# Forgetting attention and gated mixing for one prompt and eight decode rows

A Trainium2 kernel in Tile, and a series of changes to it. Each change is traced through the code, then its result is given.

The first phase normalises the 2048 prompt rows and the eight sample rows, multiplies them by the input weights in eight units, and stages queries, keys, values, gates and sample projections in DRAM tiles. The second phase runs eight attention heads: `merge` interleaves `values` of one head, `maxima` of the next, the filler projections of `fgen` and the paged decode attention of `dgen`. PE keeps the written order, and Python code paces it with an estimated clock: `later` queues a callback, `pump` issues those that are due, and `avq` delays the value matmuls by three tiles. Tiles come from tagged pools, with 10 `wk` slots, 11 `med` slots for `s4` and a few PSUM banks, and semaphores are derived from tile accesses. A last phase applies the output weights and the residual.

## The inputs

The reference program's inputs, by name, type and shape:

~~~text
x_prompt: float32 [1, 2048, 1024]
x_sample: float32 [8, 1, 1024]
cache_k: float32 [1, 40, 128, 8, 64]
cache_v: float32 [1, 40, 128, 8, 64]
cache_logf: float32 [1, 40, 128, 8]
page_table: int32 [8, 4]
g_norm: float32 [1, 1024]
w_in: float32 [1, 1024, 3592]
b_f: float32 [1, 8]
g_q: float32 [1, 64]
g_k: float32 [1, 64]
g_v: float32 [1, 512]
w_s: float32 [1, 4, 128, 128]
b_s: float32 [1, 4, 128]
w_out: float32 [1, 1024, 1024]
~~~

## The kernel

This version passes the check below. Parts that the changes do not touch are left out, as marked.

~~~python
from contextlib import ExitStack
import concourse.bass as bass
import concourse.tile as tile
from concourse import bass_utils, mybir
from concourse.masks import make_identity
from concourse._compat import with_exitstack
F32 = mybir.dt.float32
F32R = mybir.dt.float32r
BF16 = mybir.dt.bfloat16
I32 = mybir.dt.int32
AF = mybir.ActivationFunctionType
ALU = mybir.AluOpType
AX = mybir.AxisListType
PSUM = bass.MemoryType.PSUM
DRAM = bass.MemoryType.DRAM
P = 128
SEQ = 2048
D = 1024
KT = D // P
NT = SEQ // P
NH = 8
HD = 64
NG = 4
EPS = 1e-6
SCALE = HD ** -0.5
BIG = 1e30
DB = 8
NPG = 4
D_IN = 3592
OQ, OK, OV, OF = 0, 512, 1024, 1536
OZA, OU, OGV, OZC = 1544, 2056, 2568, 3080
NCP = 2
FILL = 0.42
LAG = 4600.0
AVLAG = 3
WK = 10
FGAP = 3000.0
NSC = 3
NTP = 2
NAV = 2
KB0 = (0, 4, 12, 24)
QCS = (0, 1, 2, 3)
POOLSUM = (1, 3)
MLEAD = 1.5
MOFF = 0.2
ACLAG = 4000.0
DEC = 7
@with_exitstack
def hymba_step(ctx, tc, x_prompt, x_sample, cache_k, cache_v, cache_logf, page_table, g_norm, w_in,
               b_f, g_q, g_k, g_v, w_s, b_s, w_out,
               y_prompt, y_sample, k_prompt, v_prompt, logf_prompt,
               k_sample, v_sample, logf_sample, gv_sample):
    nc = tc.nc
    n_phys = cache_k.shape[1]
    x = x_prompt[0]
    xs = x_sample.rearrange("b s d -> (b s) d")
# ... lines 57 to 66 left out
    gvs_out = gv_sample[0].rearrange("b s g c -> (b s) (g c)")
    ck = cache_k[0].rearrange("n p h d -> n p (h d)")
    cv = cache_v[0].rearrange("n p h d -> n p (h d)")
    clf = cache_logf[0]
    const = ctx.enter_context(tc.tile_pool(name="const", bufs=1))
    big = ctx.enter_context(tc.tile_pool(name="big", bufs=16))
    med = ctx.enter_context(tc.tile_pool(name="med", bufs=11))
    wk = ctx.enter_context(tc.tile_pool(name="wk", bufs=WK))
    sm = ctx.enter_context(tc.tile_pool(name="sm", bufs=12))
    dr = ctx.enter_context(tc.tile_pool(name="dr", bufs=1, space=DRAM))
    cnt = [0]
    def tname(t):
        cnt[0] += 1
        return f"{t}_{cnt[0]}"
    def s8(dt=F32, t="s8"):
        return big.tile([P, 2048], dt, tag="s8", name=tname(t))
    def s4(dt=F32, t="s4"):
        return med.tile([P, D], dt, tag="s4", name=tname(t))
    def raw2():
        return med.tile([P, 512], F32, tag="raw", bufs=3, name=tname("raw"))
    def s2(dt=F32, t="s2"):
        return wk.tile([P, 512], dt, tag="t2", name=tname(t))
    def small(n):
        return sm.tile([P, 8], F32, tag="sm", name=tname("sm"))[:, :n]
    pool_of = {}
    def bank(tag, n=512):
        pool, bufs = pool_of[tag]
        return pool.tile([P, n], F32, tag=tag, bufs=bufs, name=tname(tag))
    class Pe:
        clock = 0.0
        waiting = []
        given = 0
    def pe(ns):
        Pe.clock += ns
    def later(ns, fn):
        Pe.given += 1
        Pe.waiting.append((Pe.clock + ns, Pe.given, fn))
        Pe.waiting.sort(key=lambda w_: w_[:2])
    def pump(all_=False):
        while Pe.waiting and (all_ or Pe.waiting[0][0] <= Pe.clock):
            Pe.waiting.pop(0)[2]()
    def mm(out, lhsT, rhs, start, stop, ns):
        nc.tensor.matmul(out, lhsT, rhs, start=start, stop=stop)
        pe(ns)
    def transpose(out, in_, idn):
        nc.tensor.transpose(out, in_, idn)
        pe(109)
    ctx.enter_context(tc.manual_schedule(engines={mybir.EngineType.PE}))
    ident = const.tile([P, P], F32, name="ident")
    make_identity(nc, ident)
    identb = const.tile([P, P], BF16, name="identb")
    nc.vector.tensor_copy(identb, ident)
    maskf = s2(t="maskf")[:, :P]
    nc.gpsimd.memset(maskf, 0.0)
    nc.gpsimd.affine_select(maskf, maskf, pattern=[[-1, P]], compare_op=ALU.is_ge, fill=BIG,
                            base=0, channel_multiplier=1)
    maskb = const.tile([P, 2, P], BF16, name="maskb")
# ... lines 124 to 129 left out
    mhalf = const.tile([P, 8], F32, name="mhalf")
    nc.gpsimd.memset(mhalf, -0.5)
    zero1 = const.tile([P, 1], F32, name="zero1")
    nc.gpsimd.memset(zero1, 0.0)
    pt_sb = const.tile([1, DB * NPG], I32, name="pt_sb")
    nc.gpsimd.dma_start(pt_sb, page_table.rearrange("b n -> (b n)").unsqueeze(0))
    gT = const.tile([P, KT], F32, name="gT")
    nc.scalar.dma_start(gT, g_norm[0].rearrange("(k p) -> p k", p=P), allow_slow_non_contiguous=True)
    gqk = const.tile([P, 2, HD], F32, name="gqk")
# ... lines 139 to 141 left out
    bfb = const.tile([P, NH], F32, name="bfb")
    nc.gpsimd.dma_start(bfb, b_f[0].partition_broadcast(P))
    gvT = const.tile([P, NG], F32, name="gvT")
    nc.gpsimd.dma_start(gvT, g_v[0].rearrange("(g c) -> c g", g=NG), allow_slow_non_contiguous=True)
    bsb = const.tile([P, NG, P], F32, name="bsb")
    nc.gpsimd.dma_start(bsb.rearrange("p g t -> p (g t)"),
                        b_s[0].rearrange("g t -> (g t)").partition_broadcast(P))
    w00 = const.tile([DB, NG], F32, name="w00")
    nc.gpsimd.dma_start(w00, w_s[0][:, 0, 0].partition_broadcast(DB), allow_slow_non_contiguous=True)
    fz_all = const.tile([P, NT, NH], F32, name="fz_all")
    last = const.tile([NH, 4], F32, name="last")
    kbias = const.tile([P, NH, 40], F32, name="kbias")
    qref = const.tile([P, NH, 4], F32, name="qref")
    wst = s4(F32R, "wst").rearrange("s (g t) -> s g t", g=NG)
    hTs = const.tile([P, KT, 40], F32R, name="hTs")
    qk_hi = dr.tile([2 * 512, SEQ], F32, name="qk_hi")
    qk_lo = dr.tile([2 * 512, SEQ], F32, name="qk_lo")
    v_st = dr.tile([SEQ, NH, P], F32, name="v_st")
    mixT = dr.tile([512, SEQ], F32, name="mixT")
    mT = dr.tile([512, SEQ], F32, name="mT")
    zT = dr.tile([512, SEQ], F32, name="zT")
    aT = dr.tile([2, 512, SEQ], F32, name="aT")
    cT = dr.tile([NH, SEQ], F32, name="cT")
    rT = dr.tile([NH, SEQ], F32, name="rT")
    p_s = dr.tile([DB, D_IN], F32, name="p_s")
    q_s = dr.tile([DB, 512], F32, name="q_s")
    ones_d = dr.tile([2, SEQ], F32, name="ones_d")
    mrow = dr.tile([NH, 2, SEQ], F32, name="mrow")
    lastd = dr.tile([NH, 4], F32, name="lastd")
    tiny = dr.tile([3, DB, NH], F32, name="tiny")
    def rstd_of(ss, n, rows, inv_n):
        r = small(n)[:rows]
        nc.gpsimd.tensor_scalar(r, ss, inv_n, EPS, op0=ALU.mult, op1=ALU.add)
        nc.gpsimd.tensor_tensor(r, r, mhalf[:rows, :n], op=ALU.pow)
        return r
    def split(hi, lo, src, eng):
        if eng == "act":
            nc.scalar.copy(hi, src)
        else:
            nc.gpsimd.tensor_scalar(hi, src, 1.0, 0.0, op0=ALU.mult, op1=ALU.add)
        nc.vector.tensor_tensor(lo, src, hi.bitcast(F32), op=ALU.subtract)
    def split_weights(hi, lo, src, g, eng):
        if eng == "act":
            nc.scalar.activation(hi, src, AF.Copy, scale=g)
        else:
            nc.gpsimd.tensor_scalar(hi, src, g, 0.0, op0=ALU.mult, op1=ALU.add)
        nc.vector.scalar_tensor_tensor(lo, src, g, hi.bitcast(F32), op0=ALU.mult, op1=ALU.subtract)
    def log_sigmoid(out, z, rows, n):
# ... lines 190 to 202 left out
        nc.vector.scalar_tensor_tensor(out, z, 0.0, c, op0=ALU.min, op1=ALU.subtract)
    def load_unit(segs, raws=None):
        n = sum(m for _, m in segs)
        out = []
        for k in range(KT):
            if k % 2 == 0:
                hi, lo = (s4(F32R, t)[:, :2 * n].rearrange("p (k f) -> p k f", k=2) for t in ("wh", "wl"))
            raw = (raws[k] if raws else raw2())[:, :n]
            c0 = 0
            for (o, m) in segs:
                nc.sync.dma_start(raw[:, c0:c0 + m], w[k * P:(k + 1) * P, o:o + m])
                c0 += m
            split_weights(hi[:, k % 2], lo[:, k % 2], raw, gT[:, k:k + 1], "pool" if k % 2 else "act")
            out.append((hi[:, k % 2], lo[:, k % 2]))
        return out
    hT = []
    def norm_tile(xa, xv, rows=P):
        nc.sync.dma_start(xv, xa)
        junk = wk.tile([P, D], BF16, tag="t2", name=tname("junk"))[:rows]
        ss = small(1)[:rows]
        nc.scalar.activation(junk, xv, AF.Square, bias=zero1[:rows], accum_out=ss)
        r = rstd_of(ss, 1, rows, 1.0 / D)
        nc.vector.tensor_scalar(xv, xv, r, None, op0=ALU.mult)
        return xv
    xpair = {}
    def norm_prompt(i):
        if i < NT - 2:
            if i % 2 == 0:
                xpair[i // 2] = s8(t="xp")
            xv = xpair[i // 2][:, (i % 2) * D:(i % 2 + 1) * D]
        else:
            xv = s4(t="xt")
        return norm_tile(x[i * P:(i + 1) * P], xv)
# ... lines 236 to 248 left out
    def turn_sample(hv):
        pt = bank("tp")
        for k in range(KT):
            transpose(pt[:, k * DB:(k + 1) * DB], hv[:, k * P:(k + 1) * P], ident[:DB, :DB])
        p3 = pt[:, :KT * DB].rearrange("p (k t) -> p k t", k=KT)
        nc.vector.memset(hTs.bitcast(F32), 0.0)
        split(hTs[:, :, 0:DB], hTs[:, :, 32:32 + DB], p3, "act")
    def tok_products(unit, n, i):
        hi, lo = hT[i // 2]
        t = slice((i % 2) * P, (i % 2 + 1) * P)
        po = bank("acc")
        for k in range(KT):
            wh, wl = unit[k]
            mm(po[:, :n], hi[:, k, t], wh, k == 0, False, n * 0.422)
            mm(po[:, :n], hi[:, k, t], wl, False, False, n * 0.422)
            mm(po[:, :n], lo[:, k, t], wh, False, k == KT - 1, n * 0.422)
            pump()
        return po
    def sample_products(unit, n, segs):
        po = bank("acc")
        for k in range(KT):
            wh, wl = unit[k]
            mm(po[:40, :n], hTs[:, k], wh, k == 0, False, n * 0.422)
            mm(po[:40, :n], hTs[:, k], wl, False, k == KT - 1, n * 0.422)
            pump()
        t = s2()
        nc.scalar.copy(t[:DB, :n], po[32:32 + DB, :n])
        nc.vector.tensor_tensor(t[:DB, :n], t[:DB, :n], po[:DB, :n], op=ALU.add)
        c0 = 0
        for (o, m) in segs:
            nc.gpsimd.dma_start(p_s[:, o:o + m], t[:DB, c0:c0 + m])
            c0 += m
    def normed(src, n, width, rows=P):
        sq = s2(t="sq")[:rows, :n * width]
        nc.scalar.activation(sq, src, AF.Square, bias=zero1[:rows])
        ss = small(n)[:rows]
        nc.vector.tensor_reduce(ss, sq.rearrange("p (n d) -> p n d", n=n), axis=AX.X, op=ALU.add)
        r = rstd_of(ss, n, rows, 1.0 / width)
        o = s2(t="nrm")[:rows]
        ov = o[:, :n * width].rearrange("p (n d) -> p n d", n=n)
        nc.vector.tensor_tensor(ov, src.rearrange("p (n d) -> p n d", n=n),
                                r.unsqueeze(2).to_broadcast([rows, n, width]), op=ALU.mult)
        return o, ov
    def mul_g(ov, a, b, gap, width, rows=P):
        nc.vector.tensor_tensor(ov[:, a:b], ov[:, a:b], gap.unsqueeze(1).to_broadcast([rows, b - a, width]),
                                op=ALU.mult)
# ... lines 295 to 312 left out
            def turn():
                pt = bank("tp")
                for j in range(m // 2):
                    transpose(pt[:, j * P:(j + 1) * P], o[:, j * P:(j + 1) * P], ident)
                hi, lo = s2(F32R, "qkh")[:, :cols], s2(F32R, "qkl")[:, :cols]
                split(hi, lo, pt[:, :cols], "act")
                for src, dst in ((hi, qk_hi), (lo, qk_lo)):
                    nc.sync.dma_start(dst[f0:f0 + cols, t0:t0 + P].rearrange("(j p) t -> p j t", p=P),
                                      src.rearrange("p (j t) -> p j t", t=P).bitcast(F32))
# ... lines 322 to 336 left out
    def gv_tile(unit, i):
# ... lines 338 to 341 left out
        def mix():
            mx = s2(t="mx")
            mx3 = mx.rearrange("c (g t) -> c g t", g=NG)
            for b in range(2):
                pm = bank("pm").rearrange("c (g t) -> c g t", g=2)
                for g2 in range(2):
                    g = 2 * b + g2
# ... lines 349 to 356 left out
            nc.sync.dma_start(mixT[:, i * P:(i + 1) * P].rearrange("(g c) t -> c g t", c=P), mx3)
        later(LAG, mix)
    def feat_steps(po, unit, f0, cp):
        for cc in range(2):
            hi, lo = hT[2 * cp + cc]
            pv = po[:, cc * 256:(cc + 1) * 256]
            for k in range(KT):
                wh, wl = unit[k]
                a, b = wh[:, f0:f0 + P], wl[:, f0:f0 + P]
                mm(pv, a, hi[:, k], k == 0, False, 109)
                mm(pv, a, lo[:, k], False, False, 109)
                mm(pv, b, hi[:, k], False, k == KT - 1, 109)
                yield 327
    def run_steps(g):
        for _ in g:
            pump()
    def twice_silu(po):
        th, sz = s2(t="th"), s2(t="sz")
        nc.scalar.activation(th, po, AF.Tanh, bias=zero1, scale=0.5)
        nc.vector.scalar_tensor_tensor(sz, th, 1.0, po, op0=ALU.add, op1=ALU.mult)
        return sz
    def cols_of(t, f, cp):
        return t[f * P:(f + 1) * P, cp * 512:(cp + 1) * 512]
    def u_steps(unit, f0, f, cp, tag):
        mx = s2(t="mxu")
        nc.sync.dma_start(mx, cols_of(mixT, f, cp))
        po = bank(tag)
        yield from feat_steps(po, unit, f0, cp)
        nc.vector.scalar_tensor_tensor(mx, mx, 0.5, po, op0=ALU.mult, op1=ALU.mult)
        return mx
    def zc_steps(unit, f0, f, cp, tag, mx):
        po = bank(tag)
        yield from feat_steps(po, unit, f0, cp)
        sz = twice_silu(po)
        nc.gpsimd.tensor_tensor(mx, mx, sz, op=ALU.mult)
        nc.sync.dma_start(cols_of(mT, f, cp), mx)
    def za_steps(unit, f0, f, cp, tag):
        po = bank(tag)
        yield from feat_steps(po, unit, f0, cp)
        nc.sync.dma_start(cols_of(zT, f, cp), twice_silu(po))
    def uz_steps(uu, fu, uc, fc, f, cp, tag):
        mx = yield from u_steps(uu, fu, f, cp, tag)
        yield from zc_steps(uc, fc, f, cp, tag, mx)
    def gates():
        css = []
        on = s2(t="on")[:8]
        nc.vector.memset(on, 1.0)
        nc.sync.dma_start(ones_d.rearrange("r (n t) -> (r n) t", n=4), on)
        ones8 = s2(t="ones8")[:NH]
        nc.vector.memset(ones8, 1.0)
        lf = s2(t="lf")[:, :NT * NH]
        log_sigmoid(lf, fz_all.rearrange("p n h -> p (n h)"), P, NT * NH)
        lf3 = lf.rearrange("p (n h) -> p n h", h=NH)
        nc.sync.dma_start(lf_out.rearrange("(n p) h -> p n h", p=P), lf3, allow_slow_non_contiguous=True)
        def turn():
            for b in range(4):
                pt = bank("tp")
                for j in range(4):
                    transpose(pt[:NH, j * P:(j + 1) * P], lf3[:, 4 * b + j], ident)
                lT, cs = s2(t="lT")[:NH], s2(t="cs")[:NH]
                nc.scalar.copy(lT, pt[:NH])
                nc.vector.tensor_tensor_scan(cs, ones8, lT, 0.0 if b == 0 else last[:, b - 1:b],
                                             op0=ALU.mult, op1=ALU.add)
                nc.vector.tensor_copy(last[:, b:b + 1], cs[:, 511:512])
                nc.sync.dma_start(cT[:, b * 512:(b + 1) * 512], cs)
                css.append(cs)
            later(8000, turn_back)
        def turn_back():
            nc.sync.dma_start(lastd, last)
            nc.vector.memset(qref, 0.0)
            nc.sync.dma_start(qref[:, :, 1:4], lastd[:, 0:3].partition_broadcast(P),
                              allow_slow_non_contiguous=True)
            pt = bank("tp")
            for n in range(NT):
                transpose(pt[:, n * NH:(n + 1) * NH], css[n // 4][:, (n % 4) * P:(n % 4 + 1) * P], ident[:NH, :NH])
            cK = pt[:, :NT * NH].rearrange("p (n h) -> p h n", h=NH)
            for c in range(4):
                o, n = KB0[c], 4 * c + 4
                nc.vector.tensor_tensor(kbias[:, :, o:o + n], qref[:, :, c:c + 1].to_broadcast([P, NH, n]),
                                        cK[:, :, :n], op=ALU.subtract)
        later(8000, turn)
    B = DB
    BH = DB * NH
    am_s = dr.tile([B, D], F32, name="am_s")
    z_s = dr.tile([B, 512], F32, name="z_s")
    o_s = dr.tile([B, 512], F32, name="o_s")
    def silu2(z):
        th = s2(t="th")[:B]
        nc.scalar.activation(th, z, AF.Tanh, bias=zero1[:B], scale=0.5)
        nc.vector.scalar_tensor_tensor(th, th, 1.0, z, op0=ALU.add, op1=ALU.mult)
        return th
    def from_ps(o, n=512):
        t = s2(t="ps")[:B, :n]
        nc.sync.dma_start(t, p_s[:, o:o + n])
        return t
    def decode_gate():
        gvn, _ = normed(from_ps(OGV), NG, P, rows=B)
        gvb = s2(t="gvb")[:B]
        nc.sync.dma_start(gvb, g_v[0].partition_broadcast(B))
        nc.vector.tensor_tensor(gvn, gvn, gvb, op=ALU.mult)
        nc.sync.dma_start(gvs_out, gvn)
        m2 = s2(t="m2")[:B]
        m3 = m2.rearrange("p (g c) -> p g c", g=NG)
        nc.vector.tensor_tensor(m3, gvn.rearrange("p (g c) -> p g c", g=NG),
                                w00.unsqueeze(2).to_broadcast([B, NG, P]), op=ALU.mult)
        nc.vector.tensor_tensor(m3, m3, bsb[:B, :, 0:1].to_broadcast([B, NG, P]), op=ALU.add)
        nc.vector.scalar_tensor_tensor(m2, m2, 0.5, from_ps(OU), op0=ALU.mult, op1=ALU.mult)
        nc.vector.tensor_tensor(m2, m2, silu2(from_ps(OZC)), op=ALU.mult)
        nc.sync.dma_start(am_s[:, 512:], m2)
        nc.sync.dma_start(z_s, silu2(from_ps(OZA)))
    def decode_qk():
        nc.sync.dma_start(vs_out, p_s[:, OV:OV + 512])
        qk = []
        for (gi, o) in ((0, OQ), (1, OK)):
            t, ov = normed(from_ps(o), NH, HD, rows=B)
            mul_g(ov, 0, NH, gqk[:B, gi], HD, rows=B)
            qk.append(t)
        qn, kn = qk
        nc.sync.dma_start(ks_out, kn)
        nc.sync.dma_start(q_s, qn)
        t = s2(t="qk")[:B]
        nc.vector.tensor_tensor(t, qn, kn, op=ALU.mult)
        sself = small(NH)[:B]
        nc.vector.tensor_reduce(sself, t.rearrange("p (n d) -> p n d", n=NH), axis=AX.X, op=ALU.add)
        nc.sync.dma_start(tiny[1], sself)
        fz2 = from_ps(OF, NH)
        nc.vector.tensor_tensor(fz2, fz2, bfb[:B], op=ALU.add)
        lf2 = s2(t="lf2")[:B, :NH]
        log_sigmoid(lf2, fz2, B, NH)
        nc.sync.dma_start(lfs_out, lf2)
        nc.sync.dma_start(tiny[0], lf2)
    dmas = [None, None]
    def page_loads(b, half, jobs):
        prev = dmas.pop(0)
        for g in range(2):
            at = pt_sb[0:1, b * NPG + 2 * half + g:b * NPG + 2 * half + g + 1]
            with (tc.issue_after(prev.ins) if prev is not None else ExitStack()):
                reg = nc.sync.value_load(at, min_val=0, max_val=n_phys - 1)
            for src, dst in jobs:
                ins = nc.sync.dma_start(dst(g), src[bass.ds(reg, 1)].rearrange("o p f -> (o p) f"))
        dmas.append(ins)
    def decode_attention():
        keep = s4(t="keep")
        lfp, sc, prT = (keep[:, i * NPG * BH:(i + 1) * NPG * BH].rearrange("p (n m) -> p n m", n=NPG)
                        for i in range(3))
        for b in range(B):
            qb = s2(t="qb")
            nc.sync.dma_start(qb, q_s[b].partition_broadcast(P))
            for half in range(2):
                kb = s4(t="kb")
                page_loads(b, half, [(ck, lambda g: kb[:, g * 512:(g + 1) * 512]),
                                     (clf, lambda g: lfp[:, 2 * half + g, b * NH:(b + 1) * NH])])
                k3 = kb.rearrange("p (g f) -> p g f", g=2)
                nc.gpsimd.tensor_tensor(k3, k3, qb.unsqueeze(1).to_broadcast([P, 2, 512]), op=ALU.mult)
                nc.vector.tensor_reduce(sc[:, 2 * half:2 * half + 2, b * NH:(b + 1) * NH],
                                        kb.rearrange("p (g n d) -> p g n d", g=2, n=NH), axis=AX.X, op=ALU.add)
                yield
        yield
        run_av(0)
        one, lfT, cc = (s2(t=t)[:BH] for t in ("one", "lfT", "cc"))
        nc.vector.memset(one, 1.0)
        pt = bank("tp")
        for g in range(NPG):
            transpose(pt[:BH, g * P:(g + 1) * P], lfp[:, g], ident)
        nc.scalar.copy(lfT, pt[:BH])
        nc.vector.tensor_tensor_scan(cc, one, lfT, 0.0, op0=ALU.mult, op1=ALU.add)
        pt = bank("tp")
        for g in range(NPG):
            transpose(pt[:BH, g * P:(g + 1) * P], sc[:, g], ident)
        lg = s2(t="lg")[:BH]
        nc.vector.tensor_tensor(lg, cc, pt[:BH], op=ALU.add)
# ... lines 528 to 531 left out
        nc.vector.tensor_tensor(own[:, 0:1], own[:, 0:1], cc[:, 511:512], op=ALU.add)
        nc.vector.tensor_reduce(own[:, 2:3], lg, axis=AX.X, op=ALU.min)
        nc.vector.tensor_tensor(own[:, 2:3], own[:, 2:3], own[:, 0:1], op=ALU.min)
        nc.scalar.activation(lg, lg, AF.Exp, bias=own[:, 2:3], scale=-1.0, accum_out=own[:, 3:4])
        nc.scalar.activation(own[:, 4:5], own[:, 0:1], AF.Exp, bias=own[:, 2:3], scale=-1.0)
        nc.vector.tensor_tensor(own[:, 5:6], own[:, 3:4], own[:, 4:5], op=ALU.add)
        nc.vector.reciprocal(own[:, 6:7], own[:, 5:6])
        nc.vector.tensor_scalar(lg, lg, own[:, 6:7], None, op0=ALU.mult)
        nc.vector.tensor_tensor(own[:, 7:8], own[:, 4:5], own[:, 6:7], op=ALU.mult)
        nc.sync.dma_start(tiny[2].rearrange("b (h o) -> (b h) o", o=1), own[:, 7:8])
        yield
        yield
        run_av(0)
        pt = bank("tp")
        for g in range(NPG):
            transpose(pt[:, g * BH:(g + 1) * BH], lg[:, g * P:(g + 1) * P], ident[:BH, :BH])
        nc.scalar.copy(prT, pt[:, :NPG * BH].rearrange("p (n m) -> p n m", n=NPG))
        onef, oner = keep[:, 768:776], const.tile([P, 8], F32R, name="oner")
        nc.vector.memset(onef, 1.0)
        nc.vector.tensor_copy(oner, onef)
        yield
        for b in range(B):
            vbs = []
            for half in range(2):
                vb = s4(t="vb")
                page_loads(b, half, [(cv, lambda g: vb[:, g * 512:(g + 1) * 512])])
                v4 = vb.rearrange("p (g n d) -> p g n d", g=2, n=NH)
                pr = prT[:, 2 * half:2 * half + 2, b * NH:(b + 1) * NH]
                nc.gpsimd.tensor_tensor(v4, v4, pr.unsqueeze(3).to_broadcast([P, 2, NH, HD]), op=ALU.mult)
                nc.gpsimd.tensor_tensor(vb[:, :512], vb[:, :512], vb[:, 512:], op=ALU.add)
                vbs.append(vb[:, :512])
                yield
            nc.gpsimd.tensor_tensor(vbs[0], vbs[0], vbs[1], op=ALU.add)
            hi, lo = s2(F32R, "vh"), s2(F32R, "vl")
            split(hi, lo, vbs[0], "pool")
            def summed(b=b, hi=hi, lo=lo):
                po = bank("tp")
                mm(po[:8], oner, hi, True, False, 216)
                mm(po[:8], oner, lo, False, True, 216)
                t = s2(t="ob")[:1]
                nc.scalar.copy(t, po[:1])
                nc.sync.dma_start(o_s[b:b + 1], t)
            later(8000, summed)
    def decode_out():
        am = s4(t="am")[:B]
        a2 = am[:, :512]
        nc.sync.dma_start(am[:, 512:], am_s[:, 512:])
        prs = small(NH)[:B]
        nc.sync.dma_start(prs, tiny[2])
        nc.vector.tensor_tensor(a2.rearrange("p (n d) -> p n d", n=NH),
                                from_ps(OV).rearrange("p (n d) -> p n d", n=NH),
                                prs.unsqueeze(2).to_broadcast([B, NH, HD]), op=ALU.mult)
        ob, zb = s2(t="ob")[:B], s2(t="zb")[:B]
        nc.sync.dma_start(ob, o_s)
# ... lines 586 to 589 left out
    def out_sample(am):
        pt = bank("tp")
        for k in range(KT):
            transpose(pt[:, k * B:(k + 1) * B], am[:, k * P:(k + 1) * P], ident[:B, :B])
        p3 = pt[:, :KT * B].rearrange("p (k t) -> p k t", k=KT)
        amT = s2(F32R, "amTs")[:, :KT * 40].rearrange("p (k t) -> p k t", k=KT)
        nc.vector.memset(amT.bitcast(F32), 0.0)
        split(amT[:, :, 0:B], amT[:, :, 32:32 + B], p3, "act")
        xys = s4(t="xys")[:B]
        nc.sync.dma_start(xys, xs)
        yield
        for f in range(2):
            po = bank("acc")
            for k in range(KT):
                wh, wl = (t[:, f * 512:(f + 1) * 512] for t in wo_hl[k])
# ... lines 605 to 610 left out
            nc.vector.tensor_tensor(xf, t, xf, op=ALU.add)
        nc.sync.dma_start(ys, xys)
    SEGS = [[(0, 384)], [(384, 384)], [(768, 384)], [(1152, 392)],
            [(OGV, 512)], [(OU, 256), (OZC, 256)], [(OU + 256, 256), (OZC + 256, 256)], [(OZA, 512)]]
    WID = [sum(m for _, m in s) for s in SEGS]
    order = [3, 0, 1, 2, 4, 5, 6, 7]
    with ExitStack() as p1:
        psa = p1.enter_context(tc.tile_pool(name="psa", bufs=2, space=PSUM, reuse_waits="tile"))
        pool_of.update(acc=(psa, 4), tp=(psa, 2), pm=(psa, 2))
        normd = {0: norm_prompt(0)}
        raws = [s8(t="wraw") for _ in range(2)]
        units = {order[0]: load_unit(SEGS[order[0]], [raws[k // 4][:, (k % 4) * 512:(k % 4 + 1) * 512]
                                                      for k in range(KT)])}
# ... lines 624 to 629 left out
        def mix_weights():
            wsp = bank("tp")
            for g in range(NG):
                transpose(wsp[:, g * P:(g + 1) * P], wsr[:, g * P:(g + 1) * P], ident)
            wsp3 = wsp.rearrange("s (g t) -> s g t", g=NG)
            split(wst[:, :, :P], wst[:, :, P:], wsp3, "act")
        for pos, u in enumerate(order):
            unit = units.pop(u)
            nxt = order[pos + 1] if pos + 1 < len(order) else None
            if u <= 4:
                for i in range(NT):
                    if pos == 0:
                        if i == 0:
                            turn_tile(0, normd.pop(0))
                        if i + 2 < NT:
                            normd[i + 2] = norm_prompt(i + 2)
                        elif i + 2 == NT:
                            normd["s"] = norm_tile(xs, s4(t="xt")[:DB], DB)
                        if i + 1 < NT:
                            turn_tile(i + 1, normd.pop(i + 1))
                        else:
                            turn_sample(normd.pop("s"))
                        if i == 3:
                            mix_weights()
                    if u <= 3:
                        qkv_tile(u, unit, i)
                    else:
                        gv_tile(unit, i)
                    if i == (NT - 1 if pos == 0 else 7) and nxt is not None:
                        units[nxt] = load_unit(SEGS[nxt])
                sample_products(unit, WID[u], SEGS[u])
                if u == 3:
                    gates()
            else:
                sample_products(unit, WID[u], SEGS[u])
                for cp in range(NCP):
                    if u < 7:
                        for f in range(2):
                            run_steps(uz_steps(unit, f * P, unit, 256 + f * P, 2 * (u - 5) + f, cp, "acc"))
                    else:
                        for f in range(4):
                            run_steps(za_steps(unit, f * P, f, cp, "acc"))
                    if cp == 0 and u != 6:
                        (decode_qk if u == 5 else decode_gate)()
                    if cp == 1 and nxt is not None:
                        units[nxt] = load_unit(SEGS[nxt])
        pump(all_=True)
    p2 = ctx.enter_context(ExitStack())
    psb = p2.enter_context(tc.tile_pool(name="psb", bufs=1, space=PSUM, reuse_waits="tile"))
    pool_of.update(sc=(psb, NSC), tp=(psb, NTP), av=(psb, NAV), fl=(psb, 1))
    def fill_weights(o):
        hi, lo = (s4(F32R, t).rearrange("p (k f) -> p k f", k=KT) for t in ("fh", "fl"))
        for half in range(2):
            raw = raw2().rearrange("p (k f) -> p k f", k=4)
            nc.sync.dma_start(raw, w[half * 512:(half + 1) * 512, o:o + P].rearrange("(k p) f -> p k f", p=P))
            for k in range(4):
                kk = 4 * half + k
                nc.gpsimd.tensor_scalar(raw[:, k], raw[:, k], gT[:, kk:kk + 1], 0.0, op0=ALU.mult, op1=ALU.add)
            sl = slice(4 * half, 4 * half + 4)
            nc.gpsimd.tensor_scalar(hi[:, sl], raw, 1.0, 0.0, op0=ALU.mult, op1=ALU.add)
            nc.gpsimd.tensor_tensor(lo[:, sl], raw, hi[:, sl].bitcast(F32), op=ALU.subtract)
        return [(hi[:, k], lo[:, k]) for k in range(KT)]
    def filler():
        jobs = [(o + f * P, f) for f in range(4) for o in (OZA, OU, OZC)] if NCP < 4 else []
        nxt = fill_weights(jobs[0][0]) if jobs else None
        mxs = {}
        for n, (o, f) in enumerate(jobs):
            unit = nxt
            if n + 1 < len(jobs):
                nxt = fill_weights(jobs[n + 1][0])
            for cp in range(NCP, 4):
                if n % 3 == 0:
                    yield from za_steps(unit, 0, f, cp, "fl")
                elif n % 3 == 1:
                    mxs[cp] = yield from u_steps(unit, 0, f, cp, "fl")
# ... lines 705 to 708 left out
    debt, hold = [0.0], [0.0]
    def fill(ns):
        debt[0] += ns
        while debt[0] > 0 and Pe.clock >= hold[0]:
            got = next(fgen, None)
            if got is None:
                return
            if got == 0:
                hold[0] = Pe.clock + FGAP
            debt[0] -= got
    def load_head(h):
        k1, nb, k2, vst = s8(F32R, "k1"), s8(t="nb"), s8(F32R, "k2"), s8(F32R, "vst")
        b = 512 + h * HD
        nc.sync.dma_start(k1[:HD].bitcast(F32), qk_hi[b:b + HD])
        nc.sync.dma_start(k1[HD:].bitcast(F32), qk_lo[b:b + HD])
        q1 = load_hi(h, 0)
        nc.sync.dma_start(nb, cT[h].partition_broadcast(P))
        nc.sync.dma_start(k2[:HD].bitcast(F32), qk_hi[b:b + HD])
        nc.sync.dma_start(k2[HD:HD + 2].bitcast(F32), ones_d)
        v3 = vst.rearrange("p (n e) -> p n e", e=P)
        nc.sync.dma_start(v3.bitcast(F32), v_st[:, h].rearrange("(n p) e -> p n e", p=P))
        return dict(h=h, k1=k1, k2=k2, nb=nb, vst=v3, q1=q1)
    def pieces(nk):
        n = (nk + 511) // 512
        if nk % n == 0 and (nk // n) % 2 == 0 and nk // n >= 256:
            return [(a * (nk // n), nk // n) for a in range(n)]
        return [(a * 512, min(512, nk - a * 512)) for a in range(n)]
    def load_queries(h, c):
        t = s4(F32R, "q2")
        a, cs = h * HD, slice(c * 512, (c + 1) * 512)
        nc.sync.dma_start(t[:HD, :512].bitcast(F32), qk_hi[a:a + HD, cs])
        nc.sync.dma_start(t[HD:, :512].bitcast(F32), qk_hi[a:a + HD, cs])
        nc.sync.dma_start(t[:HD, 512:].bitcast(F32), qk_lo[a:a + HD, cs])
        nc.sync.dma_start(t[HD:HD + 2, 512:].bitcast(F32), mrow[h, :, cs])
        return t
    def load_hi(h, c):
        t = s4(F32R, "q1")
        a, cs = h * HD, slice(c * 1024, (c + 1) * 1024)
        nc.sync.dma_start(t[:HD].bitcast(F32), qk_hi[a:a + HD, cs])
        nc.sync.dma_start(t[HD:].bitcast(F32), qk_hi[a:a + HD, cs])
        return t
    def maxima(hd):
        h = hd["h"]
        mn = sm.tile([P, NT], F32, tag="mn", bufs=2, name=tname("mn"))
        for c in range(2):
            q = hd["q1"]
            if c == 0:
                hd["q1"] = load_hi(h, 1)
            for i in range(8 * c, 8 * c + 8):
                part = small(4)
                cut = pieces((i + 1) * P)
                for n, (c0, m) in enumerate(cut):
                    sp = bank("tp")[:, :m]
                    end = n == len(cut) - 1
                    mm(sp, q[:, (i % 8) * P:(i % 8 + 1) * P], hd["k1"][:, c0:c0 + m], True, not end, max(m, 256) * 0.422)
                    if end:
                        mm(sp[:, m - P:], identb, maskb[:, 0], False, True, 56)
                    nc.vector.tensor_tensor_reduce(out=sp, in0=sp, in1=hd["nb"][:, c0:c0 + m], scale=1.0,
                                                   scalar=(3.0e38 if n == 0 else part[:, n - 1:n]),
                                                   op0=ALU.add, op1=ALU.min,
                                                   accum_out=mn[:, i:i + 1] if end else part[:, n:n + 1])
                    yield m * 0.422
        md = sm.tile([P, NT], F32, tag="md", bufs=2, name=tname("md"))
        mx = sm.tile([P, 2, NT], F32R, tag="mx", bufs=2, name=tname("mx"))
        nc.gpsimd.tensor_tensor(md.rearrange("p (c n) -> p c n", c=4), qref[:, h].unsqueeze(2).to_broadcast([P, 4, 4]),
                                mn.rearrange("p (c n) -> p c n", c=4), op=ALU.subtract)
        nc.gpsimd.tensor_scalar(mx[:, 0], md, 1.0, 0.0, op0=ALU.mult, op1=ALU.add)
        nc.gpsimd.tensor_tensor(mx[:, 1], md, mx[:, 0].bitcast(F32), op=ALU.subtract)
        def turn():
            pt = bank("tp")
            transpose(pt[:2 * NT, :P], mx.rearrange("p r n -> p (r n)").bitcast(F32), ident)
            t = s2(t="mt")[:2 * NT, :P]
            nc.scalar.copy(t, pt[:2 * NT, :P])
            nc.sync.dma_start(mrow[h].rearrange("r (n p) -> (r n) p", p=P), t)
        later(2500, turn)
    avq = []
    def run_av(keep):
        while len(avq) > keep:
            avq.pop(0)()
    due = {}
    def flush(slot, fn=None):
        if slot in due and fn in (None, due[slot]):
            due.pop(slot)()
    def values(hd):
        h = hd["h"]
        pump(all_=True)
        rs = sm.tile([P, NT], F32, tag="rs", bufs=2, name=tname("rs"))
        nxt = load_queries(h, QCS[0])
        for at, c in enumerate(QCS):
            q = nxt
            if at < 3:
                nxt = load_queries(h, QCS[at + 1])
            acc = aux[:, (at % 2) * 512:(at % 2 + 1) * 512]
            st = {}
            for kt in range(4 * c + 4):
                n0 = max(0, kt - 4 * c) * P
                ns = max(512 - n0, 256) * 0.422
                sp = bank("sc")
                ks = slice(kt * P, (kt + 1) * P)
                mm(sp[:, n0:], hd["k1"][:, ks], q[:, n0:512], True, False, ns)
                if kt >= 4 * c:
                    mm(sp[:, n0:n0 + P], identb, maskb[:, 1], False, False, 56)
                mm(sp[:, n0:], hd["k2"][:HD + 2, ks], q[:HD + 2, 512 + n0:], False, True, ns)
                if kt == 0:
                    flush(at % 2)
                p = acc if kt == 0 else s2(t="p")
                nc.scalar.activation(p[:, n0:], sp[:, n0:], AF.Exp, bias=kbias[:, h, KB0[c] + kt:KB0[c] + kt + 1], scale=-1.0)
                hi, lo = s2(F32R, "ph"), s2(F32R, "pl")
                split(hi[:, n0:], lo[:, n0:], p[:, n0:], "act")
                if kt > 0:
                    (nc.gpsimd if c in POOLSUM else nc.vector).tensor_tensor(acc[:, n0:], acc[:, n0:], p[:, n0:], op=ALU.add)
                def step(kt=kt, hi=hi, lo=lo, n0=n0, ns=ns, acc=acc, c=c, st=st, at=at):
                    if kt == 0:
                        st["av"] = bank("av")
                    av, fin = st["av"], kt == 4 * c + 3
                    mm(av[:, n0:], hd["vst"][:, kt], hi[:, n0:], kt == 0, False, ns)
                    mm(av[:, n0:], hd["vst"][:, kt], lo[:, n0:], False, fin, ns)
                    if fin:
                        t = s2(t="at")
                        nc.scalar.copy(t, av)
                        for e in range(2):
                            o = h * HD
                            nc.sync.dma_start(aT[e, o:o + HD, c * 512:(c + 1) * 512], t[e * HD:(e + 1) * HD])
                        def add_up():
                            pt = bank("tp")
                            for j in range(4):
                                transpose(pt[:, j * P:(j + 1) * P], acc[:, j * P:(j + 1) * P], ident)
                            nc.vector.tensor_reduce(rs[:, 4 * c:4 * c + 4], pt.rearrange("p (j k) -> p j k", j=4),
                                                    axis=AX.X, op=ALU.add)
                        due[at % 2] = add_up
                        later(ACLAG, lambda: flush(at % 2, add_up))
                avq.append(step)
                c0 = Pe.clock
                run_av(AVLAG)
                yield 2 * ns + Pe.clock - c0
        def done():
            nc.vector.reciprocal(rs, rs)
            pt = bank("tp")
            transpose(pt[:NT, :P], rs, ident)
            t = s2(t="rt")[:NT, :P]
            nc.scalar.copy(t, pt[:NT, :P])
            nc.sync.dma_start(rT[h].rearrange("(n p) -> n p", p=P), t)
        avq.append(lambda: later(ACLAG + 3000, done))
    MT = 17408 * 0.422
    VT = 17408 * 0.422 * 4
    tiles = [0]
    def merge(vg, mg, ratio):
        vdone = mdone = 0.0
        while vg or mg:
            if mg and (not vg or mdone / MT <= (vdone / VT - MOFF) * MLEAD):
                c = next(mg, None)
                if c is None:
                    mg = None
                    continue
                mdone += c
            else:
                c = next(vg, None)
                if c is None:
                    vg = None
                    continue
                vdone += c
                tiles[0] += 1
                if tiles[0] % DEC == 0:
                    next(dgen, None)
            fill(c * ratio)
            pump()
    heads = {0: load_head(0)}
    aux = s8(t="aux")
    dgen = decode_attention()
    merge(None, maxima(heads[0]), 2.0)
    for h in range(NH):
        hd = heads.pop(h)
        if h + 1 < NH:
            heads[h + 1] = load_head(h + 1)
        merge(values(hd), maxima(heads[h + 1]) if h + 1 < NH else None, FILL)
    run_av(0)
    pump(all_=True)
    hold[0] = 0.0
    while next(fgen, None) is not None:
        pass
    p2.close()
    psc = ctx.enter_context(tc.tile_pool(name="psc", bufs=1, space=PSUM, reuse_waits="tile"))
    pool_of.update(acc=(psc, 5), tp=(psc, 3))
    wo_hl = []
    for k in range(KT):
        if k < 7:
            t = s8(F32R, "wo")
            hi, lo = t[:, :D], t[:, D:]
        else:
            hi, lo = s4(F32R, "woh"), s4(F32R, "wol")
        for b in range(2):
            raw = raw2()
            nc.sync.dma_start(raw, wo[k * P:(k + 1) * P, b * 512:(b + 1) * 512])
            split(hi[:, b * 512:(b + 1) * 512], lo[:, b * 512:(b + 1) * 512], raw, "pool" if b else "act")
        wo_hl.append((hi, lo))
    def rows_of(t, t0):
        return t[:, t0:t0 + P].rearrange("(k p) t -> p k t", p=P)
# ... lines 906 to 946 left out
_INS = ['x_prompt', 'x_sample', 'cache_k', 'cache_v', 'cache_logf', 'page_table', 'g_norm', 'w_in',
        'b_f', 'g_q', 'g_k', 'g_v', 'w_s', 'b_s', 'w_out']
_OUTS = [((1, 2048, 1024), 'float32'), ((8, 1, 1024), 'float32'), ((1, 1, 2048, 8, 64), 'float32'),
         ((1, 1, 2048, 8, 64), 'float32'), ((1, 1, 2048, 8), 'float32'), ((1, 8, 1, 8, 64), 'float32'),
         ((1, 8, 1, 8, 64), 'float32'), ((1, 8, 1, 8), 'float32'), ((1, 8, 1, 4, 128), 'float32')]
def kernel(**inputs):
# ... lines 953 to 959 left out
    for name in _INS:
        a = _np.ascontiguousarray(inputs[name])
        arrays[f"in_{name}_dram"] = a
        args.append(nc.dram_tensor(f"in_{name}_dram", a.shape, _mybir.dt.from_np(a.dtype), kind="ExternalInput").ap())
    for i, (shape, dtype) in enumerate(_OUTS):
        dt = _mybir.dt.from_np(_np.dtype(dtype))
        args.append(nc.dram_tensor(f"out_{i}_dram", shape, dt, kind="ExternalOutput").ap())
# ... lines 967 to 971 left out
~~~

## The check

Each version is built for the chip and then run in the instruction-level simulator with its race detector on. The run must end, and the outputs must be finite and agree with the reference within bounds. A version can fail by a data race (a PSUM bank conflict among them), a semaphore race, a deadlock, NaN or inf, wrong values, a read of memory that it has not written, or a refusal by the build. The simulator fills memory that was never written with NaN and refuses most reads of bytes that still belong to an earlier tile. Tile gives a tile its slot at its first write; tiles of one tag take their slots in the order in which the code first writes them, while other ready work may be reordered; a deadlock over slots is found when the kernel is built.

## Change 1, to the kernel above

~~~diff
--- before.py
+++ after.py
@@ -44,7 +44,7 @@
 MLEAD = 1.5
 MOFF = 0.2
 ACLAG = 4000.0
-DEC = 7
+DEC = 10
 @with_exitstack
 def hymba_step(ctx, tc, x_prompt, x_sample, cache_k, cache_v, cache_logf, page_table, g_norm, w_in,
                b_f, g_q, g_k, g_v, w_s, b_s, w_out,
~~~

The change raises `DEC` from 7 to 10, so `merge` advances `dgen` once every ten tiles of `values` instead of every seven. Two things are to be checked: whether `dgen` runs to its end, with all eight rows of `o_s` stored, before `decode_out` reads them, and whether the `run_av(0)` calls in `decode_attention` still come before the `t2` tiles that follow them need slots.

`values` yields once per key tile, 4 + 8 + 12 + 16 = 40 times a head, so eight heads bring `tiles[0]` to 320 and `tiles[0] % DEC == 0` holds 32 times. In `decode_attention` the key loop yields 16 times, the softmax part four times and the value loop 16 times, and the tail of row 7 takes one more advance: 37. Row `b` reaches `later(8000, summed)` on advance 23 + 2b. Advance 31 finishes row 4, and advance 32 stops at the second `yield` of row 5. After the heads come `run_av(0)`, `pump(all_=True)` and the `fgen` loop, which do not advance `dgen`.

The `run_av(0)` calls stand in the generator, ahead of `one`, `lfT`, `cc` and of the transposes of `lg`. Advances 18 and 20 reach them in that order, so that place holds.

`nc.sync.dma_start(o_s[b:b + 1], t)` is issued for rows 0 to 4. `nc.sync.dma_start(ob, o_s)` in `decode_out` loads all eight, so rows 5 to 7 deliver memory that was never written.

Verdict: it produces NaN or inf.

Result: the version produced NaN or inf.

~~~text
NonfiniteError: o_s_137 has 1536 nan elements, 37.5%
~~~

## Change 2, to the kernel above

~~~diff
--- before.py
+++ after.py
@@ -30,7 +30,7 @@
 OQ, OK, OV, OF = 0, 512, 1024, 1536
 OZA, OU, OGV, OZC = 1544, 2056, 2568, 3080
 NCP = 2
-FILL = 0.42
+FILL = 0.85
 LAG = 4600.0
 AVLAG = 3
 WK = 10
@@ -43,7 +43,6 @@
 POOLSUM = (1, 3)
 MLEAD = 1.5
 MOFF = 0.2
-ACLAG = 4000.0
 DEC = 7
 @with_exitstack
 def hymba_step(ctx, tc, x_prompt, x_sample, cache_k, cache_v, cache_logf, page_table, g_norm, w_in,
@@ -95,13 +94,10 @@
     class Pe:
         clock = 0.0
         waiting = []
-        given = 0
     def pe(ns):
         Pe.clock += ns
     def later(ns, fn):
-        Pe.given += 1
-        Pe.waiting.append((Pe.clock + ns, Pe.given, fn))
-        Pe.waiting.sort(key=lambda w_: w_[:2])
+        Pe.waiting.append((Pe.clock + ns, len(Pe.waiting), fn))
     def pump(all_=False):
         while Pe.waiting and (all_ or Pe.waiting[0][0] <= Pe.clock):
             Pe.waiting.pop(0)[2]()
@@ -785,10 +781,6 @@
     def run_av(keep):
         while len(avq) > keep:
             avq.pop(0)()
-    due = {}
-    def flush(slot, fn=None):
-        if slot in due and fn in (None, due[slot]):
-            due.pop(slot)()
     def values(hd):
         h = hd["h"]
         pump(all_=True)
@@ -809,15 +801,13 @@
                 if kt >= 4 * c:
                     mm(sp[:, n0:n0 + P], identb, maskb[:, 1], False, False, 56)
                 mm(sp[:, n0:], hd["k2"][:HD + 2, ks], q[:HD + 2, 512 + n0:], False, True, ns)
-                if kt == 0:
-                    flush(at % 2)
                 p = acc if kt == 0 else s2(t="p")
                 nc.scalar.activation(p[:, n0:], sp[:, n0:], AF.Exp, bias=kbias[:, h, KB0[c] + kt:KB0[c] + kt + 1], scale=-1.0)
                 hi, lo = s2(F32R, "ph"), s2(F32R, "pl")
                 split(hi[:, n0:], lo[:, n0:], p[:, n0:], "act")
                 if kt > 0:
                     (nc.gpsimd if c in POOLSUM else nc.vector).tensor_tensor(acc[:, n0:], acc[:, n0:], p[:, n0:], op=ALU.add)
-                def step(kt=kt, hi=hi, lo=lo, n0=n0, ns=ns, acc=acc, c=c, st=st, at=at):
+                def step(kt=kt, hi=hi, lo=lo, n0=n0, ns=ns, acc=acc, c=c, st=st):
                     if kt == 0:
                         st["av"] = bank("av")
                     av, fin = st["av"], kt == 4 * c + 3
@@ -829,14 +819,11 @@
                         for e in range(2):
                             o = h * HD
                             nc.sync.dma_start(aT[e, o:o + HD, c * 512:(c + 1) * 512], t[e * HD:(e + 1) * HD])
-                        def add_up():
-                            pt = bank("tp")
-                            for j in range(4):
-                                transpose(pt[:, j * P:(j + 1) * P], acc[:, j * P:(j + 1) * P], ident)
-                            nc.vector.tensor_reduce(rs[:, 4 * c:4 * c + 4], pt.rearrange("p (j k) -> p j k", j=4),
-                                                    axis=AX.X, op=ALU.add)
-                        due[at % 2] = add_up
-                        later(ACLAG, lambda: flush(at % 2, add_up))
+                        pt = bank("tp")
+                        for j in range(4):
+                            transpose(pt[:, j * P:(j + 1) * P], acc[:, j * P:(j + 1) * P], ident)
+                        nc.vector.tensor_reduce(rs[:, 4 * c:4 * c + 4], pt.rearrange("p (j k) -> p j k", j=4),
+                                                axis=AX.X, op=ALU.add)
                 avq.append(step)
                 c0 = Pe.clock
                 run_av(AVLAG)
@@ -848,7 +835,7 @@
             t = s2(t="rt")[:NT, :P]
             nc.scalar.copy(t, pt[:NT, :P])
             nc.sync.dma_start(rT[h].rearrange("(n p) -> n p", p=P), t)
-        avq.append(lambda: later(ACLAG + 3000, done))
+        avq.append(lambda: later(2000, done))
     MT = 17408 * 0.422
     VT = 17408 * 0.422 * 4
     tiles = [0]
~~~

The change moves the `add_up` work into the last `step` of a chunk, drops `due`, `flush` and `ACLAG`, leaves `Pe.waiting` unsorted, shortens the delay of `done` and about doubles `FILL`. Two things are to be checked: whether those transposes read `acc` before a later chunk rewrites that half of `aux`, and whether callbacks held in append order still free their `wk` slots without a deadlock.

The last `step` of a chunk is appended after that chunk's final add into `acc`, and `run_av(AVLAG)` pops it at most three tiles later. Counting a head's tiles from 0, chunk 0's transposes are issued by tile 6 and its half is rewritten at tile 12; chunk 1's at 14 against 24; chunk 2's at 26 against the next head; chunk 3's at the next head's tile 1 against tile 4. Each read precedes the rewrite in the code, so the `Exp` waits for it. The lambda of `done` follows all four in `avq`, so `rs` is complete.

The printed delays are 2000, 2500, 4600 and 8000 ns. A callback ahead of another was appended earlier, so append order holds none beyond 8000 ns from its own append. In the second phase only `summed` captures `wk` tiles, and 8000 is its own delay; `done` and the `turn` of `maxima` hold `sm` tiles. In the first, `turn_back` holds four `cs`, and 8000 ns add at most three 3889 ns tiles with one `o` each: seven of ten slots. `FILL` only paces `next(fgen, None)`.

Verdict: it passes the check.

Result: the version passed the check.

## Change 3, to the kernel above

~~~diff
--- before.py
+++ after.py
@@ -44,7 +44,7 @@
 MLEAD = 1.5
 MOFF = 0.2
 ACLAG = 4000.0
-DEC = 7
+DEC = 10
 @with_exitstack
 def hymba_step(ctx, tc, x_prompt, x_sample, cache_k, cache_v, cache_logf, page_table, g_norm, w_in,
                b_f, g_q, g_k, g_v, w_s, b_s, w_out,
@@ -368,8 +368,10 @@
                 mm(pv, b, hi[:, k], False, k == KT - 1, 109)
                 yield 327
     def run_steps(g):
-        for _ in g:
+        for n, _ in enumerate(g):
             pump()
+            if n % DEC == DEC - 1:
+                next(dgen, None)
     def twice_silu(po):
         th, sz = s2(t="th"), s2(t="sz")
         nc.scalar.activation(th, po, AF.Tanh, bias=zero1, scale=0.5)
@@ -486,14 +488,13 @@
         nc.sync.dma_start(lfs_out, lf2)
         nc.sync.dma_start(tiny[0], lf2)
     dmas = [None, None]
-    def page_loads(b, half, jobs):
+    def page_loads(b, g, jobs):
         prev = dmas.pop(0)
-        for g in range(2):
-            at = pt_sb[0:1, b * NPG + 2 * half + g:b * NPG + 2 * half + g + 1]
-            with (tc.issue_after(prev.ins) if prev is not None else ExitStack()):
-                reg = nc.sync.value_load(at, min_val=0, max_val=n_phys - 1)
-            for src, dst in jobs:
-                ins = nc.sync.dma_start(dst(g), src[bass.ds(reg, 1)].rearrange("o p f -> (o p) f"))
+        at = pt_sb[0:1, b * NPG + g:b * NPG + g + 1]
+        with (tc.issue_after(prev.ins) if prev is not None else ExitStack()):
+            reg = nc.sync.value_load(at, min_val=0, max_val=n_phys - 1)
+        for src, dst in jobs:
+            ins = nc.sync.dma_start(dst, src[bass.ds(reg, 1)].rearrange("o p f -> (o p) f"))
         dmas.append(ins)
     def decode_attention():
         keep = s4(t="keep")
@@ -502,17 +503,15 @@
         for b in range(B):
             qb = s2(t="qb")
             nc.sync.dma_start(qb, q_s[b].partition_broadcast(P))
-            for half in range(2):
-                kb = s4(t="kb")
-                page_loads(b, half, [(ck, lambda g: kb[:, g * 512:(g + 1) * 512]),
-                                     (clf, lambda g: lfp[:, 2 * half + g, b * NH:(b + 1) * NH])])
-                k3 = kb.rearrange("p (g f) -> p g f", g=2)
-                nc.gpsimd.tensor_tensor(k3, k3, qb.unsqueeze(1).to_broadcast([P, 2, 512]), op=ALU.mult)
-                nc.vector.tensor_reduce(sc[:, 2 * half:2 * half + 2, b * NH:(b + 1) * NH],
-                                        kb.rearrange("p (g n d) -> p g n d", g=2, n=NH), axis=AX.X, op=ALU.add)
-                yield
+            for g in range(NPG):
+                kb = s2(t="kb")
+                hs = slice(b * NH, (b + 1) * NH)
+                page_loads(b, g, [(ck, kb), (clf, lfp[:, g, hs])])
+                nc.gpsimd.tensor_tensor(kb, kb, qb, op=ALU.mult)
+                nc.vector.tensor_reduce(sc[:, g, hs], kb.rearrange("p (n d) -> p n d", n=NH), axis=AX.X, op=ALU.add)
+                if g % 2:
+                    yield
         yield
-        run_av(0)
         one, lfT, cc = (s2(t=t)[:BH] for t in ("one", "lfT", "cc"))
         nc.vector.memset(one, 1.0)
         pt = bank("tp")
@@ -541,7 +540,6 @@
         nc.sync.dma_start(tiny[2].rearrange("b (h o) -> (b h) o", o=1), own[:, 7:8])
         yield
         yield
-        run_av(0)
         pt = bank("tp")
         for g in range(NPG):
             transpose(pt[:, g * BH:(g + 1) * BH], lg[:, g * P:(g + 1) * P], ident[:BH, :BH])
@@ -551,19 +549,21 @@
         nc.vector.tensor_copy(oner, onef)
         yield
         for b in range(B):
-            vbs = []
-            for half in range(2):
-                vb = s4(t="vb")
-                page_loads(b, half, [(cv, lambda g: vb[:, g * 512:(g + 1) * 512])])
-                v4 = vb.rearrange("p (g n d) -> p g n d", g=2, n=NH)
-                pr = prT[:, 2 * half:2 * half + 2, b * NH:(b + 1) * NH]
-                nc.gpsimd.tensor_tensor(v4, v4, pr.unsqueeze(3).to_broadcast([P, 2, NH, HD]), op=ALU.mult)
-                nc.gpsimd.tensor_tensor(vb[:, :512], vb[:, :512], vb[:, 512:], op=ALU.add)
-                vbs.append(vb[:, :512])
-                yield
-            nc.gpsimd.tensor_tensor(vbs[0], vbs[0], vbs[1], op=ALU.add)
+            hs = slice(b * NH, (b + 1) * NH)
+            vs = []
+            for g in range(NPG):
+                vb = s2(t="vb")
+                page_loads(b, g, [(cv, vb)])
+                v3 = vb.rearrange("p (n d) -> p n d", n=NH)
+                nc.gpsimd.tensor_tensor(v3, v3, prT[:, g, hs].unsqueeze(2).to_broadcast([P, NH, HD]), op=ALU.mult)
+                vs.append(vb)
+                if g % 2:
+                    nc.gpsimd.tensor_tensor(vs[0], vs[0], vs.pop(), op=ALU.add)
+                    if g == 3:
+                        nc.gpsimd.tensor_tensor(vs[0], vs[0], vs.pop(), op=ALU.add)
+                    yield
             hi, lo = s2(F32R, "vh"), s2(F32R, "vl")
-            split(hi, lo, vbs[0], "pool")
+            split(hi, lo, vs[0], "pool")
             def summed(b=b, hi=hi, lo=lo):
                 po = bank("tp")
                 mm(po[:8], oner, hi, True, False, 216)
@@ -614,6 +614,7 @@
             [(OGV, 512)], [(OU, 256), (OZC, 256)], [(OU + 256, 256), (OZC + 256, 256)], [(OZA, 512)]]
     WID = [sum(m for _, m in s) for s in SEGS]
     order = [3, 0, 1, 2, 4, 5, 6, 7]
+    dgen = decode_attention()
     with ExitStack() as p1:
         psa = p1.enter_context(tc.tile_pool(name="psa", bufs=2, space=PSUM, reuse_waits="tile"))
         pool_of.update(acc=(psa, 4), tp=(psa, 2), pm=(psa, 2))
@@ -660,6 +661,8 @@
                 sample_products(unit, WID[u], SEGS[u])
                 if u == 3:
                     gates()
+                if u == 2:
+                    decode_qk()
             else:
                 sample_products(unit, WID[u], SEGS[u])
                 for cp in range(NCP):
@@ -669,8 +672,8 @@
                     else:
                         for f in range(4):
                             run_steps(za_steps(unit, f * P, f, cp, "acc"))
-                    if cp == 0 and u != 6:
-                        (decode_qk if u == 5 else decode_gate)()
+                    if u == 7 and cp == 0:
+                        decode_gate()
                     if cp == 1 and nxt is not None:
                         units[nxt] = load_unit(SEGS[nxt])
         pump(all_=True)
@@ -867,14 +870,12 @@
                     vg = None
                     continue
                 vdone += c
-                tiles[0] += 1
-                if tiles[0] % DEC == 0:
-                    next(dgen, None)
             fill(c * ratio)
             pump()
     heads = {0: load_head(0)}
     aux = s8(t="aux")
-    dgen = decode_attention()
+    for _ in dgen:
+        pass
     merge(None, maxima(heads[0]), 2.0)
     for h in range(NH):
         hd = heads.pop(h)
~~~

The change starts `dgen` in the first phase, paced by `run_steps`, calls `decode_qk` at `u == 2`, loads pages singly into `s2` tiles, and drains `dgen` before the first `merge`. Two things are to be checked: whether the `p_s` columns that `decode_qk` reads are stored by then, and whether `keep` and the tiles that pending `summed` calls hold leave enough `med` and `wk` slots.

`sample_products` of units 3, 0, 1 and 2 stores columns 1152 to 1543, 0 to 383, 384 to 767 and 768 to 1151 of `p_s`. `if u == 2:` stands after the last of them, and `decode_qk` reads from `OQ` up to the end of `OF`, column 1543. All of it is stored, and `run_steps` first advances `dgen` in unit 5, after `q_s`.

An `uz_steps` run of 32 steps advances `dgen` three times, a `za_steps` run of 16 once: 12 + 12 + 8 = 32 of 37 advances. In `med` a unit takes 8 slots, `wst` one until the last `mix` and `keep` one: 10 of 11. Rows finish more than 10000 ns apart there, so at most one `summed`, with its 8000 ns, is pending, and the `pump(all_=True)` that ends the phase issues what is left of rows 0 to 4. `for _ in dgen:` then finishes rows 5, 6 and 7. While row 7 loads, two pending `summed` hold 4 `wk` slots and its `vb` tiles take at most 4; at the end three hold 6 of 10. These loads and Pool operations need no later PE instruction, so the value loop ends and `keep` is freed without waiting on `merge`.

Verdict: it passes the check.

Result: the version passed the check.

## Change 4, to the kernel above

~~~diff
--- before.py
+++ after.py
@@ -99,9 +99,7 @@
     def pe(ns):
         Pe.clock += ns
     def later(ns, fn):
-        Pe.given += 1
-        Pe.waiting.append((Pe.clock + ns, Pe.given, fn))
-        Pe.waiting.sort(key=lambda w_: w_[:2])
+        Pe.waiting.append((Pe.clock + ns, len(Pe.waiting), fn))
     def pump(all_=False):
         while Pe.waiting and (all_ or Pe.waiting[0][0] <= Pe.clock):
             Pe.waiting.pop(0)[2]()
~~~

The change makes `later` append to `Pe.waiting` without sorting, so `pump` takes callbacks in the order given rather than by due time. Two things are to be checked: whether callbacks queued behind `turn`, `turn_back` or `summed` still free their `wk` slots before PE waits on a tile needing one, and whether every `add_up` still runs before its half of `aux` is rewritten and before `done`.

The printed delays run from 2500 ns in `maxima` to 8000 ns for the `turn` of `gates`, `turn_back` and `summed`. A callback ahead of another was appended earlier, so in append order none waits beyond 8000 ns from its own append. In the second phase only `summed` captures `wk` tiles, `hi` and `lo`, and 8000 is its own delay; `done` and the `turn` of `maxima` hold `sm` tiles, `add_up` holds `aux`. In the first phase the `turn` of `gates` holds `lf` and `ones8`, and `turn_back` after it holds four `cs` tiles. A tile of unit 0 is 24 matmuls of 162 ns, 3889 ns, so 8000 ns put at most three `o` tiles behind either: at most seven of ten slots.

The last `step` of a chunk sets `due[at % 2] = add_up`. `flush(at % 2)` stands before the `kt == 0` `Exp` that rewrites that half, and issues an `add_up` that `pump` has not reached; the queued lambda then finds no entry or another function and does nothing. `done` enters `Pe.waiting` from `avq` after chunk 3's lambda, so all four `add_up` calls precede it.

Verdict: it passes the check.

Result: the version passed the check.

## Change 5, to the kernel above

~~~diff
--- before.py
+++ after.py
@@ -669,8 +669,8 @@
                     else:
                         for f in range(4):
                             run_steps(za_steps(unit, f * P, f, cp, "acc"))
-                    if cp == 0 and u != 6:
-                        (decode_qk if u == 5 else decode_gate)()
+                    if u == 7 and cp == 0:
+                        decode_gate()
                     if cp == 1 and nxt is not None:
                         units[nxt] = load_unit(SEGS[nxt])
         pump(all_=True)
~~~

The change replaces the conditional call of `decode_qk` or `decode_gate` at `cp == 0` with a call of `decode_gate` when `u == 7 and cp == 0`. Two things are to be checked: whether the `p_s` columns that `decode_gate` reads are stored at that point, and whether `q_s`, `tiny` and the outputs `ks_out`, `vs_out` and `lfs_out` are written by the time they are needed.

`decode_gate` reads `p_s` from `OGV`, `OU`, `OZC` and `OZA`. Unit 4 stores `OGV`, units 5 and 6 store `OU` and `OZC` in halves, and `sample_products` of unit 7 stores `OZA` before the `cp` loop. At `u == 7 and cp == 0` every column it reads is stored, and the old line called it at this same point.

The replaced line also called `decode_qk` at `u == 5`, while the new one selects only `decode_gate`. `nc.sync.dma_start(q_s, qn)` stands in `decode_qk`, so `q_s` is left unwritten. In head 0, after seven tiles, `next(dgen, None)` starts `decode_attention`, and `nc.sync.dma_start(qb, q_s[b].partition_broadcast(P))` spreads row 0 over 128 partitions. All of that row is memory that was never written, so the whole load is NaN.

The same function holds the stores of `tiny[0]`, `tiny[1]`, `ks_out`, `vs_out` and `lfs_out`, a second fault. The outputs are compared when the run has ended, and the softmax comes after the key loop, so the load of `q_s` is met first.

Verdict: it produces NaN or inf.

Result: the version produced NaN or inf.

~~~text
NonfiniteError: q_s_130 has 65536 nan elements, 100%
~~~

## Change 6, on top of change 3

~~~diff
--- before.py
+++ after.py
@@ -95,13 +95,10 @@
     class Pe:
         clock = 0.0
         waiting = []
-        given = 0
     def pe(ns):
         Pe.clock += ns
     def later(ns, fn):
-        Pe.given += 1
-        Pe.waiting.append((Pe.clock + ns, Pe.given, fn))
-        Pe.waiting.sort(key=lambda w_: w_[:2])
+        Pe.waiting.append((Pe.clock + ns, len(Pe.waiting), fn))
     def pump(all_=False):
         while Pe.waiting and (all_ or Pe.waiting[0][0] <= Pe.clock):
             Pe.waiting.pop(0)[2]()
@@ -854,7 +851,6 @@
         avq.append(lambda: later(ACLAG + 3000, done))
     MT = 17408 * 0.422
     VT = 17408 * 0.422 * 4
-    tiles = [0]
     def merge(vg, mg, ratio):
         vdone = mdone = 0.0
         while vg or mg:
~~~

The change makes `later` append to `Pe.waiting` without sorting, and removes `Pe.given` and the list `tiles`. Two things are to be checked: whether callbacks queued behind one with a longer delay, such as `turn_back` or `summed`, free their `wk` slots before PE waits on a tile needing one, and whether each `add_up` still reads its half of `aux` before a later chunk overwrites it.

In the version it starts from, `dgen` is drained before the first `merge`. In the first phase `summed` entries begin in unit 6, all with 8000 ns, so append order is their due order, and `pump(all_=True)` ends the phase. The drain appends three more; the `turn` of `maxima(heads[0])` behind them holds `mx` from `sm`, and `pump(all_=True)` in `values` empties the list. From then on `add_up` lambdas, `turn` and `done` are queued, holding `aux` and `sm` tiles but no `wk` slot. Earlier, `turn_back` holds four `cs` tiles, and its 8000 ns cover at most three tiles of 24 × 162 = 3889 ns, each leaving one `o`: seven of ten slots.

`done`, with 7000 ns, can stand ahead of chunk 0's 4000 ns lambda. `flush(at % 2)` comes before the `kt == 0` `Exp` that rewrites a half and issues the `add_up` still in `due`, so the read comes first. Chunk 3's lambda is appended before `done`. `Pe.given` served only the sort, and `merge` no longer counts in `tiles`.

Verdict: it passes the check.

Result: the version passed the check.
